# A change to a kernel

A Trainium2 kernel in raw Bass. Each change is traced through the code before it is run; then its result is given, and at the end why.

## The inputs

From the reference program:

~~~python
D_MODEL = 1024
BATCH = 1
SEQ = 512
DEPTH = 2
N_MIXERS = 2
S5_GROUP = 16
S5_GROUPS = D_MODEL // S5_GROUP
S5_STATE = 64
N_HEADS = 16
HEAD_DIM = D_MODEL // N_HEADS
IDX_HEADS = 8
IDX_DIM = 64
TOPK_MAX = 256
Q_BLOCK = 128
ROPE_THETA = 10000.0
D_FF = ((8 * D_MODEL // 3 + 255) // 256) * 256
N_S5 = (DEPTH + 1) // 2
N_DSA = DEPTH // 2
DSA_PROJ = 3 * D_MODEL + IDX_HEADS * IDX_DIM + IDX_DIM + IDX_HEADS
EPS = 1e-6
DEPTH_2 = 1
ATT_HEADS = 8
ATT_HEAD_DIM = 64
ATT_WIDTH = ATT_HEADS * ATT_HEAD_DIM
ATT_PATTERNS = ((128, 1), (512, 4), (2048, 16))
ATT_BLOCK = 128
SSD_HEADS = 8
SSD_HEAD_DIM = 64
SSD_WIDTH = SSD_HEADS * SSD_HEAD_DIM
SSD_GROUPS = 2
SSD_STATE = 128
SSD_CHUNK = 128
SSD_CONV_CH = SSD_WIDTH + 2 * SSD_GROUPS * SSD_STATE
DT_MIN = 0.001
DT_MAX = 0.1
LRU_WIDTH = 512
LRU_BLOCKS = 8
LRU_BLOCK_W = LRU_WIDTH // LRU_BLOCKS
LRU_C = 8.0
CONV_WIDTH = 4
D_MIX = ATT_WIDTH + SSD_WIDTH + LRU_WIDTH
NORM_EPS = 1e-6
SSD_NORM_EPS = 1e-5
def setup_inputs(seed=0):
    out = dict(first_inputs(seed))
    for name, value in second_inputs(seed + 1).items():
        if name != "x":
            out[name + "_2"] = value
    return out
def setup_inputs(seed=0):
    import zlib
    import numpy as np
    out = dict(_drawn_inputs(seed))
    spreads = {}
    factors = {'s5_lambda_re': 52.363,
     'dsa_q_norm': 8.0,
     'dsa_k_norm': 8.0,
     'ssd_conv_b_2': 5.132,
     'ssd_d_2': 4.4,
     'ssd_norm_2': 2.91,
     'lru_ba_2': 64.0,
     'lru_bx_2': 57.412,
     'lru_conv_b_2': 3.732,
     'norm_ffn_2': 3.263}
    for name, (base, spread) in spreads.items():
        noise = np.random.default_rng([zlib.crc32(name.encode()), seed]).standard_normal(out[name].shape)
        drawn = base * np.exp(spread * noise) if base else spread * noise
        out[name] = jnp.asarray(drawn.astype(out[name].dtype))
    for name, factor in factors.items():
        out[name] = (out[name] * factor).astype(out[name].dtype)
    return out
~~~

## The kernel

This version passes the check below. Parts that the changes do not touch are left out, as marked.

~~~python
import math
from contextlib import ExitStack
from itertools import count
import numpy as np
import concourse.bass as bass
from concourse import mybir
F32 = mybir.dt.float32
F32R = mybir.dt.float32r
ALU = mybir.AluOpType
ACT = mybir.ActivationFunctionType
AX_X = mybir.AxisListType.X
P = 128
D = 1024
T = 512
KT = D // P
TB = T // P
# ... lines 17 to 21 left out
NH, HD, IH = 16, 64, 8
TOPK = 128
SSD_EPS = 1e-5
AH, SH, SG, SN = 8, 8, 2, 128
XT, LT, CW = 8, 4, 4
# ... lines 27 to 30 left out
NC = T // CH
# ... lines 32 to 38 left out
R = 4
LOOK = 3
# ... lines 41 to 68 left out
def dilated_bias():
# ... lines 70 to 73 left out
    bias = -slopes[:, None, None] * dist + np.log(np.maximum(count, 1))
# ... lines 75 to 81 left out
PHASES = {"glu": 2 * KT, "gu0": 2 * FT, "down0": FT, "dsa": 4 * 7 + 1, "wo": KT, "gu1": 2 * FT, "down1": FT,
          "mix": 33, "out": 12, "gu2": 2 * FT, "down2": FT}
FIRST = dict(zip(PHASES, np.cumsum([0, *PHASES.values()]).tolist()))
N_UNITS = sum(PHASES.values())
def build(nc, d, out):
    ctx = ExitStack()
    with ctx:
        def sem(name):
            return ctx.enter_context(nc.semaphore(name))
        base = (nc.sbuf_base + 63) // 64 * 64
        end = nc.sbuf_usable_end
        def at(name, shape, offset, dt=F32):
            return nc.alloc_sbuf_tensor_at(name, [P, *shape], dt, offset=offset)
        KB = 1024
        RAW, HI, LO = base, base + 16 * KB, base + 32 * KB
        X = base + 48 * KB
        CST = X + 16 * KB
        SCR = CST + 4 * KB
        HT = SCR + 12 * KB
        BIGR = HT + 32 * KB
# ... lines 102 to 118 left out
        ps = ctx.enter_context(nc.psum_tensor("ps", [P, 8, T], F32))
        def const(name):
            return cst[:, CONST_AT[name]:CONST_AT[name] + CONST_WIDTH[name]]
        ident, ones, eps = const("ident"), const("ones"), const("eps")
        raw_landed = [sem(f"raw_landed{s}") for s in range(R)]
        hi_ready = sem("w_hi_ready")
        lo_ready = sem("w_lo_ready")
        unit_used = sem("unit_used")
        consts_landed = sem("consts_landed")
        def after(s, before=0):
            return lambda n: (s, n + before)
        def unit(k, it=None, per=R):
# ... lines 131 to 133 left out
        def load_units(sp, phase, view, after_head=None):
            n0, n = FIRST[phase], PHASES[phase]
            head = n % R if n0 else R
            def load(k, src, it=None):
                slot, number, _ = unit(k, it)
                if it is not None or k >= R:
                    sp.wait_ge(lo_ready, number - (R - 1))
                sp.dma_start(raw[slot][:], src).then_inc(raw_landed[slot], 16)
            for u in range(head):
                load(n0 + u, view[u])
            if after_head:
                after_head(sp)
            if n - head:
                with sp.Fori(0, (n - head) // R) as it:
                    for u in range(R):
                        load(n0 + head + u, view[bass.ds(it * R + (head + u), 1)].rearrange("a p n -> p (a n)"), it)
            assert (n - head) % R == 0
        def split_hi(act, k, it=None, per=R):
            if it is None and k >= N_UNITS:
                return
            slot, number, use = unit(k, it, per)
            act.wait_ge(raw_landed[slot], use * 16)
# ... lines 156 to 171 stand in the diff
            pe.matmul(o, wh, al, start=False, stop=False)
            return pe.matmul(o, wl, ah, start=False, stop=stop)
        def root_reciprocal(dve, out, m, t):
            dve.reciprocal(out, out)
# ... lines 176 to 187 left out
        braw = at("s5_b", [2, G * GH], RING + 1 * KB)
        craw = at("s5_c", [2, G * GH], RING + 9 * KB)
        bbar = at("s5_bbar", [2, G * GH], RING + 17 * KB)
        NT9 = (CH + 1) * G * 4
        pw = [at(f"s5_pw{n}", [CH + 1, G], RING + 25 * KB + NT9 * n) for n in range(7)]
        turn, pw_re, pw_im, pw_ims, pw_re2, pw_imn, wave = pw
# ... lines 194 to 228 left out
        S = {n: sem("s5_" + n) for n in (
# ... lines 230 to 233 left out
        toep_landed = [sem(f"s5_toep_landed{n}") for n in range(2)]
# ... lines 235 to 240 left out
        def s5_sync(sp):
# ... lines 242 to 249 left out
            def shift_taps(e, p, use):
                sp.wait_ge(S["conv_ready"], e + 1)
                sp.wait_ge(S["y_done"], e * 2 + 2)
# ... lines 253 to 267 left out
        def s5_gpsimd(pool):
# ... lines 269 to 299 left out
            def states_out(e, p):
                gs = bass.ds(e * QG, QG)
                pool.wait_ge(S["y_done"], e * 2 + 2)
# ... lines 303 to 321 left out
        def s5_scalar(act):
# ... lines 323 to 328 left out
            act.activation(small[:, 0, :], log_dt, ACT.Exp).then_inc(S["dt"], 1)
            act.wait_ge(S["turn"], 1)
# ... lines 331 to 347 left out
            act.activation(rstd5[:], sumsq[:], ACT.Sqrt, bias=eps, scale=1.0 / D).then_inc(S["std"], 1)
            act.drain().then_inc(S["prologue"], 1)
            def angles(e, p):
# ... lines 351 to 357 left out
                act.activation(cos_t[p][:], cos_t[p][:], ACT.Copy, scale=-2.0, bias=1.0).then_inc(S["half_ready"], 1)
# ... lines 359 to 361 left out
                act.wait_ge(S["y_done"], e * 2 + 2)
                act.activation(u_q[p][:], xs[:, bass.ds(e * QG, QG), :], ACT.Copy).then_inc(S["u_copied"], 1)
            def gelu(e, p):
# ... lines 365 to 369 left out
                act.activation(h_hi[:, bass.ds(e, 1), :], t32[p][:].unsqueeze(1), ACT.Copy).then_inc(S["yhi_ready"], 1)
# ... lines 371 to 384 left out
            def outputs(e):
                act.wait_ge(S["yT_ready"], e + 1)
                for b in range(QG // 4):
                    act.wait_ge(S["y_done"], e * 2 + (b + 5))
# ... lines 389 to 410 left out
        def s5_vector(dve):
# ... lines 412 to 438 left out
            dve.tensor_scalar(turn[:], turn[:], 0.5, -0.5, ALU.min, ALU.max).then_inc(S["turn"], 1)
# ... lines 440 to 452 left out
            a1, den, t0, t1, qr, qi, t2, t3 = (small[:, n, :] for n in range(5, 13))
# ... lines 454 to 505 left out
            def low(e, p):
                dve.wait_ge(S["yhi_ready"], e + 1)
                at_ = bass.ds(e, 1)
                dve.tensor_tensor(h_lo[:, at_, :], t32[p][:].unsqueeze(1), h_hi[:, at_, :].bitcast(F32), ALU.subtract)\
                    .then_inc(S["ylo_ready"], 1)
            def recurrence(e, p):
                dve.wait_ge(S["half_ready"], e + 3)
                dve.wait_ge(S["w_ready"], e + 3)
                n1 = NC - 1
# ... lines 515 to 517 left out
                dve.tensor_tensor(ztmp[:, :, 1:NC], wsw[:, :, 0:n1], sin_t[p][:, :, 1:NC], ALU.mult).then_inc(S["w_free"], 1)
# ... lines 519 to 525 left out
                dve.wait_ge(S["y_done"], e * 2 + 2)
# ... lines 527 to 553 left out
        def s5_tensor(pe):
# ... lines 555 to 585 left out
            def outputs(e, p, use, between=None):
# ... lines 587 to 598 left out
                for g in range(QG):
                    last = pe.matmul(out_of(g), zout[p][:, g, :], wout[p][:, g, :, :], start=False, stop=g % 4 == 3)
                    if g % 4 == 3:
                        last.then_inc(S["y_done"], 1)
# ... lines 603 to 625 left out
        class Gated:
            scaled = sem("gate_scaled")
            gate_done = sem("gate_done")
            pair_done = sem("pair_done")
            part_hi = sem("part_hi")
            out_ready = sem("pair_ready")
# ... lines 632 to 667 left out
        def ffn_scalar(act, ph):
            with act.Fori(0, ph.pairs // 2) as it:
                for jj in range(2):
# ... lines 671 to 673 left out
                    act.wait_ge(ph.scaled, it * 2 + (ph.before - KT + jj + 1))
# ... lines 675 to 678 left out
        def ffn_vector(dve, ph):
            with dve.Fori(0, ph.pairs // 2) as it:
                for jj in range(2):
                    k = FIRST[ph.name] + 2 * jj
                    dve.wait_ge(unit_used, done(unit(k, it)[1]))
                    dve.tensor_tensor(sq[jj][:], ps[:, 2 * jj, :], spread[:], ALU.mult).then_inc(ph.scaled, 1)
# ... lines 685 to 691 left out
                    dve.tensor_tensor(hid_lo[:, at_, :], t32[jj][:].unsqueeze(1), hid_hi[:, at_, :].bitcast(F32),
                                      ALU.subtract).then_inc(ph.out_ready, 1)
# ... lines 694 to 720 left out
        class Rows:
            tile_done = sem("rows_tile_done")
            x_ready = sem("rows_x_ready")
            sq_ready = sem("rows_sq_ready")
            acc_ready = sem("rows_acc_ready")
# ... lines 726 to 729 left out
        LAST = 2
        def rows_tensor(pe, ph, banks):
            n0, n = FIRST[ph.name], ph.k_tiles
            def products(k, kt, o, it=None, start=False, stop=False):
                slot = k % R
                cols = slice(o * P, (o + 1) * P)
                if it is None:
                    ah, al = ph.src_hi[:, kt, :], ph.src_lo[:, kt, :]
                else:
                    one = bass.ds(it * R + kt, 1)
                    ah, al = (s[:, one, :].rearrange("p a t -> p (a t)") for s in (ph.src_hi, ph.src_lo))
                return mm3(pe, ps[:, o, :], w_hi[slot][:, cols], w_lo[slot][:, cols], ah, al, start, stop)
            def whole(kt, it=None):
                _, number, _ = unit(n0 + kt, it)
                pe.wait_ge(lo_ready, number + 1)
                pe.wait_ge(*ph.in_ready((kt if it is None else it * R + kt) + 1))
                for o, wait in banks if kt == 0 and it is None else [(o, None) for o in range(KT)]:
                    if wait is not None:
                        pe.wait_ge(*wait)
                    last = products(n0 + kt, kt, o, it, start=(kt == 0 and it is None))
                last.then_inc(unit_used, 1)
            head = (n - R) % R or R
            for kt in range(head):
                whole(kt)
            if n - R > head:
                with pe.Fori(0, (n - R - head) // R) as it:
                    for kt in range(R):
                        whole(head + kt, it)
            for kt in range(n - R, n - LAST):
                whole(kt)
            pe.wait_ge(lo_ready, n0 + n)
            pe.wait_ge(*ph.in_ready(n))
            for o in range(KT):
                for kt in range(n - LAST, n):
                    last = products(n0 + kt, kt, o, stop=(kt == n - 1))
                last.then_inc(ph.tile_done, 1)
            pe.drain().then_inc(unit_used, LAST)
        def rows_scalar(act, ph, nm=None):
            n0, n = FIRST[ph.name], ph.k_tiles
# ... lines 769 to 817 left out
        class Norm:
            sum_ready = sem("norm_sum_ready")
            mean_ready = sem("norm_mean_ready")
            std_ready = sem("norm_std_ready")
            rstd_ready = sem("norm_rstd_ready")
            rstd_spread = sem("norm_spread")
            hi_done = sem("norm_hi_done")
            h_ready = sem("norm_h_ready")
# ... lines 826 to 850 left out
        def norm_high(act, nm, o):
            act.activation(h_hi[:, o, :], xT[:, o, :], ACT.Copy, scale=gain_of(nm, o)).then_inc(nm.hi_done, 1)
        def norm_low(dve, nm, o):
            dve.wait_ge(nm.hi_done, nm.before + o + 1)
            dve.scalar_tensor_tensor(h_lo[:, o, :], xT[:, o, :], gain_of(nm, o), h_hi[:, o, :].bitcast(F32), ALU.mult, ALU.subtract)\
                .then_inc(nm.h_ready, 1)
        def glu_norm_scalar(act, nm, ph):
            act.wait_ge(unit_used, done(FIRST[ph.name] + PHASES[ph.name] - 1))
            for o in range(KT):
                act.wait_ge(ph.pair_done, ph.before + o + 3)
                norm_high(act, nm, o)
# ... lines 862 to 877 stand in the diff
                self.p_ready = sem(name + "_p_ready")
# ... lines 879 to 1004 stand in the diff
            o6[0] += -(-4 * int(np.prod(shape)) // 32) * 32
            assert o6[0] <= end, name
            return at(name, shape, off)
        qT = dsabuf("qT", [KT, T])
        kT = dsabuf("kT", [KT, T])
        val = dsabuf("val", [TB, D])
        raw_off = o6[0]
        rawp = [dsabuf(f"rawp{n}", [TB, GROUP]) for n in range(2)]
        rope_off = o6[0]
        rope_a = dsabuf("rope_a", [2, GROUP])
        rope_b = dsabuf("rope_b", [2, GROUP])
        qi_off = o6[0]
        qiT = dsabuf("qiT", [IH // 2, T])
        kiT = dsabuf("kiT", [T])
        kin = dsabuf("kin", [TB, 2 * HD])
# ... lines 1020 to 1025 stand in the diff
        nmax = dsabuf("nmax", [TB * NH])
        den = dsabuf("den", [TB * NH])
# ... lines 1028 to 1035 stand in the diff
            "par_landed", "raw_ready", "sums_ready", "std_ready", "roped", "tr_ready", "tr_evac", "rem_copied", "wi_scale", "rem_turned", "rem_ready",
            "ki_ready", "val_ready", "idx_ready", "relu_ready", "relu_used")}
        att1 = Attention("att1", NH, qT, kT, val,
                         lambda tb, h: const("causal") if tb == 0 else score[tb][:, 0:(tb + 1) * P], pr, pt, nmax, den, h_hi, h_lo)
# ... lines 1040 to 1044 left out
        RAWBUF = {g: n % 2 for n, g in enumerate(ROT)}
        n_dsa = FIRST["dsa"] if "dsa" in FIRST else 0
        def end_of(g):
            return n_dsa + UNIT_OF[g] + (0 if g == REM else 3)
        def project_narrow(pe, w0, width, copied, buf):
            slot, number, _ = unit(w0)
            pe.wait_ge(lo_ready, number + 1)
            for kt in range(KT):
                cols = slice(kt * P, kt * P + width)
# ... lines 1054 to 1081 left out
        def dsa_tensor(pe, nm):
# ... lines 1083 to 1107 left out
            for n in range(3 * IH):
                tb, h = 1 + n // IH, n % IH
                rows = slice(HD * (h % 2), HD * (h % 2 + 1))
                keys = (tb + 1) * P
# ... lines 1112 to 1117 left out
            for g, last, before in ((K0, Q1, Q0), (K1, K0, Q1), (V0, K1, K0)):
                pe.wait_ge(A["raw_ready"], ROT.index(before) + 1)
                if before != Q0:
                    pe.wait_ge(A["tr_evac"], 5 + 4 * (ROT.index(before) - 1))
                def turn_before():
                    pe.wait_ge(A["raw_ready"], ROT.index(last) + 1)
                    transposes(before)
                proj(g, aside=turn_before)
            pe.wait_ge(A["raw_ready"], ROT.index(K1) + 1)
            pe.wait_ge(A["tr_evac"], 5 + 4 * ROT.index(K0))
# ... lines 1128 to 1131 left out
            pe.wait_ge(A["tr_evac"], 5 + 4 * ROT.index(K1))
            attn_tensor(pe, att1, banks_free=(A["val_ready"], 2))
        def dsa_scalar(act, nm):
# ... lines 1135 to 1154 left out
            def tr_out(g):
                n = ROT.index(g)
                first = 4 * n + (1 if n else 0)
                for c in range(4):
                    act.wait_ge(A["tr_ready"], first + c + 1)
                    o = {QI: qiT[:, c, :], Q0: qT[:, c, :], Q1: qT[:, 4 + c, :], K0: kT[:, c, :], K1: kT[:, 4 + c, :]}[g]
                    act.activation(o, ps[:, 4 * HALF_T[g] + c, :], ACT.Copy).then_inc(A["tr_evac"], 1)
# ... lines 1162 to 1170 left out
            act.activation(relu[1][0:HD + IH, :], ps[0:HD + IH, 4, :], ACT.Copy).then_inc(A["rem_copied"], 1)
# ... lines 1172 to 1184 left out
            act.activation(kiT[:], ps[:, 4, :], ACT.Copy).then_inc(A["tr_evac"], 1)
            for n in range(3 * IH):
                tb = 1 + n // IH
                keys = (tb + 1) * P
# ... lines 1189 to 1191 left out
                act.activation(relu[n % 2][:, 0:keys], ps[:, 4 + n % 2, 0:keys], ACT.Relu).then_inc(A["relu_ready"], 1)
# ... lines 1193 to 1201 left out
            for half, g in ((0, V0), (1, V1)):
# ... lines 1203 to 1207 left out
                for tb in range(TB):
                    last = act.activation(val[:, tb, half * GROUP:(half + 1) * GROUP], ps[:, 4 * HALF[g] + tb, :], ACT.Copy,
                                          scale=factor(tb))
                last.then_inc(A["val_ready"], 1)
            attn_scalar(act, att1)
        def dsa_vector(dve, nm):
# ... lines 1214 to 1238 left out
            def head_sums(g):
                dve.wait_ge(A["raw_ready"], ROT.index(g) + 1)
# ... lines 1241 to 1243 left out
            def head_norm(g):
                dve.wait_ge(A["std_ready"], ROT.index(g))
# ... lines 1246 to 1272 left out
            for n in range(3 * IH):
                tb, h = 1 + n // IH, n % IH
                keys = (tb + 1) * P
# ... lines 1276 to 1281 left out
            def select(rounds):
                def one():
                    for tb in range(1, TB):
                        dve.max(top8[:, tb - 1, :], score[tb][:, 0:(tb + 1) * P])
                    dve.drain()
                    for tb in range(1, TB):
                        s = score[tb][:, 0:(tb + 1) * P]
                        dve.match_replace(s, top8[:, tb - 1, :], s, TAKEN)
                    dve.drain()
# ... lines 1291 to 1309 left out
            attn_vector(dve, att1)
        o7 = [BIGR]
        def mixbuf(name, shape, dt=F32):
            off = o7[0]
            o7[0] += -(-4 * int(np.prod(shape)) // 32) * 32
            assert o7[0] <= end, name
            return at(name, shape, off, dt)
        v2 = mixbuf("v2", [TB, GROUP])
        conv_off = o7[0]
        convT = mixbuf("convT", [XT + LT, T])
        gqk_off = o7[0]
        gqkT = mixbuf("gqkT", [12, T])
# ... lines 1322 to 1327 stand in the diff
        lvec = mixbuf("lvec", [3, LT])
        svec = mixbuf("svec", [3, SH])
        sp8 = mixbuf("sp8", [6, LT])
        factors = mixbuf("factors", [T])
# ... lines 1332 to 1334 left out
        nmax2, den2 = mixbuf("nmax2", [TB * AH]), mixbuf("den2", [TB * AH])
        lmat_off = o7[0]
        lmat = mixbuf("lmat", [SH, P])
        r4, i4 = at("r4", [LT, T], bias_off), at("i4", [LT, T], bias_off + 8 * KB)
        a4 = at("a4", [LT, T], SCR)
        asq = [at(f"asq{n}", [T], SCR + 8 * KB + 2 * KB * n) for n in range(2)]
        H2 = HT + 24 * KB
        xdt, xdec, ysk0, ysk1, prev, junk = (at(n, [GROUP], SCR + 2 * KB * m)
                                             for m, n in enumerate(("xdt", "xdec", "ysk0", "ysk1", "prev", "junk")))
        ysk = [ysk0, ysk1]
# ... lines 1345 to 1352 stand in the diff
        gT = gqkT[:, 0:LT, :]
        dt_cols = gqkT[:, 0, :]
        q2T, k2T = gqkT[:, 4:8, :], gqkT[:, 8:12, :]
        M = {n: sem("mix_" + n) for n in (
            "par_landed", "bias_landed", "factors", "scaled", "tap_ready", "conv_done", "silu_ready", "copied", "gelu_ready", "z_ready", "v_ready",
# ... lines 1358 to 1360 left out
            "y_std", "y_done", "yT_ready", "l_hi")}
        att2 = Attention("att2", AH, q2T, k2T, v2, lambda tb, h: abias[:, h, (TB - 1 - tb) * P:T], pr2, pt2, nmax2, den2, mix_hi, mix_lo)
        n_mix = FIRST["mix"]
# ... lines 1364 to 1383 left out
        def mix_tensor(pe, nm):
# ... lines 1385 to 1410 left out
            def gates_of(j0):
                pe.wait_ge(M["conv_done"], 4 + j0 + 2)
                for j in range(j0, j0 + 2):
                    for which in range(2):
                        if j >= 2:
                            pe.wait_ge(M["lru_gates"], 2 * (j - 2) + which + 1)
# ... lines 1417 to 1486 left out
                for h in range(SH):
                    last = pe.matmul(ps[:, 7, h * HD:(h + 1) * HD], lmat[:, h, :], xdt[:, h * HD:(h + 1) * HD], start=True, stop=True)
                last.then_inc(M["yd_ps"], 1)
            pe.wait_ge(M["y_ready"], TB)
# ... lines 1491 to 1499 stand in the diff
        def mix_scalar(act, nm):
            def tap(index, b, n):
                w = convw[:, index, :].rearrange("p a k -> p (a k)")
                act.wait_ge(M["scaled"], n)
                act.activation(convT[:, index, :].rearrange("p a t -> p (a t)"), t32[b % 2][:], ACT.Identity,
                               bias=w[:, CW:CW + 1], scale=w[:, CW - 1:CW]).then_inc(M["tap_ready"], 1)
            def split(u):
                split_hi(act, n_mix + u + LOOK)
# ... lines 1508 to 1514 left out
            act.activation(factors[:], ps[:, 7, :], ACT.Copy).then_inc(M["factors"], 1)
            for b in range(4):
                tap(bass.ds(XT + b, 1), b, b + 1)
            def sigmoids(j0):
                for j in range(j0, j0 + 2):
                    for which in range(2):
                        act.wait_ge(M["lru_ps"], 2 * j + which + 1)
                        act.activation((r4, i4)[which][:, j, :], ps[:, 4 + 2 * (j % 2) + which, :], ACT.Sigmoid,
                                       bias=lvec[:, which, j:j + 1]).then_inc(M["lru_gates"], 1)
# ... lines 1524 to 1531 left out
            act.activation(dt_cols[0:SH, :], ps[0:SH, 4, :], ACT.Copy).then_inc(M["dt_copied"], 1)
            act.wait_ge(M["lru_small"], 1)
            act.activation(sp8[:, 0, :], sp8[:, 0, :], ACT.Exp, scale=-1.0).then_inc(M["lru_e"], 1)
            act.activation(svec[:, 1, :], svec[:, 1, :], ACT.Exp).then_inc(M["lru_e"], 1)
# ... lines 1536 to 1539 left out
            act.activation(dts[:, 2, :], dts[:, 1, :], ACT.Exp, scale=-1.0).then_inc(M["dt_sum"], 1)
# ... lines 1541 to 1555 left out
            act.activation(tot[:], ps[:, 5, 0:TB * SH], ACT.Copy).then_inc(M["acs_out"], 1)
# ... lines 1557 to 1567 left out
            act.activation(dtdec[:], dtdec[:], ACT.Exp).then_inc(M["dec_out"], 1)
# ... lines 1569 to 1576 left out
            def group_roots(c):
                act.wait_ge(M["y_ready"], c + 1)
                if c:
                    act.wait_ge(M["y_done"], c)
# ... lines 1581 to 1583 left out
                act.activation(gstd[:], gsum[:], ACT.Sqrt, bias=const("eps_ssd"), scale=1.0 / 256).then_inc(M["y_std"], 1)
            for c in range(TB):
# ... lines 1586 to 1590 left out
                act.activation(btok[:], ps[:, 1, 0:SG * SN], ACT.Copy).then_inc(M["b_out"], 1)
                split(TILE0 + j + 1)
                act.wait_ge(M["seg_ready"], c + 1)
                act.activation(lmat[:], lmat[:], ACT.Exp).then_inc(M["L_exp"], 1)
# ... lines 1595 to 1602 left out
            for m in range(4):
                act.wait_ge(M["yT_ready"], m + 1)
                act.activation(mix_hi[:, 4 + m, :], ps[:, 4 + m, :], ACT.Copy).then_inc(M["l_hi"], 1)
            for j in range(LT):
                act.activation(mix_hi[:, 8 + j, :], xT3[:, j, :], ACT.Copy).then_inc(M["l_hi"], 1)
        def mix_vector(dve, nm):
# ... lines 1609 to 1611 left out
            def taps(index, bank, n, number):
# ... lines 1613 to 1616 left out
                dve.tensor_tensor(x[:], ps[:, bank, :], factors[:], ALU.mult).then_inc(M["scaled"], 1)
# ... lines 1618 to 1669 left out
            dve.tensor_tensor(dtdec[:], tot[:], acs[:], ALU.subtract).then_inc(M["dec_in"], 1)
# ... lines 1671 to 1678 left out
            def heads(ap):
# ... lines 1680 to 1686 left out
            def group_norm(c):
# ... lines 1688 to 1695 left out
                last.then_inc(M["y_done"], 1)
# ... lines 1697 to 1699 left out
            for c in range(TB):
# ... lines 1701 to 1708 left out
                dve.tensor_tensor(heads(ysk[c % 2][:]), x, bc(svec[:, 2, :], 2, HD), ALU.mult).then_inc(M["x_out"], 1)
# ... lines 1710 to 1720 left out
                if c:
                    dve.wait_ge(M["yo_ps"], c)
                    dve.tensor_tensor(heads(xdec[:]), heads(ps[:, 1, :]), bc(eacs[:, hs], 2, HD), ALU.mult).then_inc(M["yo_out"], 1)
# ... lines 1724 to 1741 left out
            for m in range(8):
                dve.wait_ge(M["l_hi"], m + 1)
                src = ps[:, 4 + m, :] if m < 4 else xT3[:, m - 4, :]
                dve.tensor_tensor(mix_lo[:, 4 + m, :], src, mix_hi[:, 4 + m, :].bitcast(F32), ALU.subtract).then_inc(mix_in, 1)
# ... lines 1746 to 1751 left out
        mix_in = sem("mix_parts")
        norms, rows = count(), count()
# ... lines 1754 to 1769 left out
        wo = rows_of("wo", KT, h_hi, h_lo, att1.tiles_ready, hi_early=KT - LAST, lo_early=KT - LAST)
# ... lines 1771 to 1779 left out
        out_ready, out_landed = sem("out_ready"), sem("out_landed")
        def after_pairs(ph):
            n = ph.before + ph.pairs
            return [(o, None) for o in range(4, 7)] + [(0, (ph.pair_done, n + 1)), (1, None), (2, (ph.pair_done, n + 2)), (3, None), (7, None)]
        block = ctx.enter_context(nc.Block())
        @block.sync
        def _(sp):
# ... lines 1787 to 1791 left out
            load_units(sp, "wo", d["w_o"])
# ... lines 1793 to 1799 left out
                sp.wait_ge(out_ready, o + 1)
                sp.dma_start(out[:, o, :], xT[:, o, :]).then_inc(out_landed, 16)
            sp.wait_ge(out_landed, 16 * KT)
# ... lines 1803 to 1809 stand in the diff
            glu_scalar(act, glu)
            glu_norm_scalar(act, norm_f0, glu)
            norm_root(act, norm_f0)
# ... lines 1813 to 1818 left out
            rows_scalar(act, wo, norm_f1)
# ... lines 1820 to 1832 left out
        def _(dve):
# ... lines 1834 to 1845 left out
            rows_vector(dve, wo, norm_f1)
# ... lines 1847 to 1855 left out
        @block.tensor
        def _(pe):
            pe.sem_inc(unit_used, 1)
            s5_tensor(pe)
            gated_tensor(pe, glu)
# ... lines 1861 to 1867 stand in the diff
            rows_tensor(pe, w_out, [(o, None) for o in range(4)] + [(o, (mix_in, o - 3)) for o in range(4, KT)])
            gated_tensor(pe, gu2, norm_f2, (w_out.x_ready, w_out.before + 2))
            rows_tensor(pe, down2, after_pairs(gu2))
            norm_sums(pe, norm_end)
            norm_spread(pe, norm_end)
def kernel(**inputs):
    import concourse.bacc as bacc
    from concourse.bass_utils import run_bass_kernel_spmd
    i = {k: np.asarray(v) for k, v in inputs.items()}
# ... lines 1877 to 1880 left out
    def pairs(gate, value):
# ... lines 1882 to 1951 left out
~~~

## The check

Each version is built for the chip and then run in the instruction-level simulator with its race detector on. The run must end, and the outputs must be finite and agree with the reference within bounds. A version can fail by a data race, a semaphore race, a deadlock, NaN or inf, wrong values, a read of memory that it has not written, or a refusal by the build. The simulator fills memory that was never written with NaN and refuses most reads of bytes that still belong to an earlier tile. The race detector takes semaphore waits and drains, with what follows from them, as order. Queue order serves between TensorE's matmuls and transposes, except in the row-tile case below; on another engine it does not order a compute instruction's write after an earlier compute instruction's read, whatever the distance. It also counts as data races, when nothing orders them, two engines on one PSUM bank and 32-partition quadrant, reads included; two matmuls from different row tiles of one tiling mode into one bank and quadrant; and two Pool instructions in which different Q7 cores both read or both write the same 16 partitions, the cores being counted from each operand's start partition. A wait on an engine's compute instruction covers its earlier compute instructions. Most reads of SBUF or PSUM bytes last written under another tensor's name are refused, padding included.

## Change 1, to the kernel above

~~~diff
--- before.py
+++ after.py
@@ -156,16 +156,16 @@
             if it is not None or k >= R:
                 act.wait_ge(unit_used, number - (R - 2))
             act.activation(w_hi[slot][:], raw[slot][:], ACT.Copy).then_inc(hi_ready, 1)
-        def split_lo_all(pool):
+        def split_lo(pool, n0, n1):
             def one(k, it=None):
                 slot, number, _ = unit(k, it)
                 pool.wait_ge(hi_ready, number + 1)
                 pool.tensor_tensor(w_lo[slot][:], raw[slot][:], w_hi[slot][:].bitcast(F32), ALU.subtract)\
                     .then_inc(lo_ready, 1)
-            with pool.Fori(0, N_UNITS // R) as it:
+            with pool.Fori(0, (n1 - n0) // R) as it:
                 for k in range(R):
-                    one(k, it)
-            for k in range(N_UNITS // R * R, N_UNITS):
+                    one(n0 + k, it)
+            for k in range(n0 + (n1 - n0) // R * R, n1):
                 one(k)
         def mm3(pe, o, wh, wl, ah, al, start, stop):
             pe.matmul(o, wh, ah, start=start, stop=False)
@@ -862,16 +862,28 @@
         def glu_norm_vector(dve, nm):
             for o in range(KT):
                 norm_low(dve, nm, o)
-        BLOCKS = [3, 2, 0, 1]
         P_AT = {3: 0, 2: 4 * P, 0: 7 * P, 1: 8 * P}
-        L_AT = {3: (0, 0), 2: (1, 0), 0: (1, 3 * P), 1: (2, 0)}
-        T_AT = {0: (3, 0), 1: (4, 0), 3: (4, 3 * P), 2: (5, 0)}
-        PT_AT = {kb: (bank - 3) * T + c for kb, (bank, c) in T_AT.items()}
         N_P = P * TB * (TB + 1) // 2
-        PR_BUFS, PT_BUFS = 3, 2
+        PR_BUFS, PIECES = 6, 5
+        LOGITS = [(0, 3), (1, 3), (0, 2), (1, 2), (0, 1), (1, 0), (1, 1), (0, 0)]
+        L_AT = {(0, 3): (0, 0), (1, 3): (1, 0), (0, 2): (2, 0), (0, 0): (2, 3 * P), (1, 2): (3, 0), (1, 0): (3, 3 * P),
+                (0, 1): (4, 0), (1, 1): (4, 2 * P)}
+        MASKS = [(0, 3), (1, 3), (1, 2), (1, 0), (0, 2), (0, 0), (0, 1), (1, 1)]
+        NTH_MASK = {which: n + 1 for n, which in enumerate(MASKS)}
+        BANK_FULL = {bank: max(n + 1 for n, which in enumerate(LOGITS) if L_AT[which][0] == bank) for bank in range(5)}
+        BANK_READ = {bank: max(NTH_MASK[which] for which in LOGITS if L_AT[which][0] == bank) for bank in range(5)}
+        TURNED = [[(0, 0, tb) for tb in range(4)],
+                  [(0, 1, 1), (0, 1, 2), (0, 1, 3), (0, 3, 3)],
+                  [(0, 2, 2), (0, 2, 3), (1, 2, 2), (1, 2, 3)],
+                  [(1, 0, tb) for tb in range(4)],
+                  [(1, 1, 1), (1, 1, 2), (1, 1, 3), (1, 3, 3)]]
+        PT_AT = {(0, 0): (0, 0), (0, 1): (1, 0), (0, 3): (1, 3 * P), (0, 2): (2, 0), (1, 2): (2, 2 * P),
+                 (1, 0): (3, 0), (1, 1): (4, 0), (1, 3): (4, 3 * P)}
+        PV_BANK, T_BANK = 5, 6
         class Attention:
             def __init__(self, name, heads, qT, kT, val, mask, pr, pt, nmax, den, hi, lo):
                 self.heads, self.qT, self.kT, self.val, self.mask = heads, qT, kT, val, mask
+                self.pairs = heads // 2
                 self.pr, self.pt, self.nmax, self.den, self.hi, self.lo = pr, pt, nmax, den, hi, lo
                 self.L_ready = sem(name + "_L_ready")
                 self.masked = sem(name + "_masked")
@@ -879,126 +891,164 @@
                 self.r_ready = sem(name + "_r_ready")
                 self.scaled = sem(name + "_scaled")
                 self.pT_ready = sem(name + "_pT_ready")
-                self.pt_out = sem(name + "_pt_out")
+                self.pt_dve = sem(name + "_pt_dve")
+                self.pt_act = sem(name + "_pt_act")
                 self.pv_done = sem(name + "_pv_done")
                 self.o_hi = sem(name + "_o_hi")
                 self.o_done = sem(name + "_o_done")
             def tiles_ready(self, n):
-                return self.o_done, 2 * n
+                return self.o_done, n
+            def piece_out(self, j, k):
+                return (self.pt_act, 2 * j + k // 2 + 1) if k % 2 else (self.pt_dve, 3 * j + k // 2 + 1)
+            def probs(self, j, s):
+                return self.pr[(2 * j + s) % PR_BUFS]
         def attn_tensor(pe, a, banks_free=None):
-            def logits(h):
-                rows = slice(HD * (h % 2), HD * (h % 2 + 1))
-                for k, tb in enumerate(BLOCKS):
-                    bank, c = L_AT[tb]
-                    if h and tb != 0:
-                        pe.wait_ge(a.masked, TB * (h - 1) + {3: 1, 2: 3, 1: 4}[tb])
+            def logits(j, these):
+                for n in these:
+                    s, tb = LOGITS[n]
+                    rows = slice(HD * s, HD * (s + 1))
+                    bank, c = L_AT[s, tb]
+                    if j:
+                        pe.wait_ge(a.masked, 8 * (j - 1) + BANK_READ[bank])
                     keys = (tb + 1) * P
-                    last = pe.matmul(ps[:, bank, c:c + keys], a.qT[rows, h // 2, tb * P:(tb + 1) * P], a.kT[rows, h // 2, 0:keys],
-                                     start=True, stop=True)
-                    if tb != 2:
-                        last.then_inc(a.L_ready, 1)
-            def turn(h):
-                pe.wait_ge(a.scaled, h + 1)
-                for bank, kbs in ((3, (0,)), (4, (1, 3)), (5, (2,))):
-                    if h:
-                        pe.wait_ge(a.pt_out, 3 * (h - 1) + bank - 2)
-                    for kb in kbs:
-                        for tb in range(kb, TB):
-                            c = T_AT[kb][1] + (tb - kb) * P
-                            p = P_AT[tb] + kb * P
-                            last = pe.transpose(ps[:, bank, c:c + P], a.pr[h % PR_BUFS][:, p:p + P], ident)
-                    last.then_inc(a.pT_ready, 1)
-            def values(h):
-                pe.wait_ge(a.pt_out, 3 * (h + 1))
-                if h >= 2:
-                    pe.wait_ge(a.o_done, h - 1)
-                for kb in range(TB):
-                    n = T - kb * P
-                    last = pe.matmul(ps[:, 6 + h % 2, kb * P:T], a.val[:, kb, (h // 2) * P:(h // 2 + 1) * P],
-                                     a.pt[h % PT_BUFS][:, PT_AT[kb]:PT_AT[kb] + n], start=(kb == 0), stop=(kb == TB - 1))
+                    pe.matmul(ps[:, bank, c:c + keys], a.qT[rows, j, tb * P:(tb + 1) * P], a.kT[rows, j, 0:keys],
+                              start=True, stop=True).then_inc(a.L_ready, 1)
+            def turn(j, k):
+                n = PIECES * j + k
+                if n >= 2:
+                    pe.wait_ge(*a.piece_out((n - 2) // PIECES, (n - 2) % PIECES))
+                for m, (s, kb, tb) in enumerate(TURNED[k]):
+                    p = P_AT[tb] + kb * P
+                    last = pe.transpose(ps[:, T_BANK + n % 2, m * P:(m + 1) * P], a.probs(j, s)[:, p:p + P], ident)
+                last.then_inc(a.pT_ready, 1)
+            def values(j):
+                def product(s, kb, start, stop):
+                    k, c = PT_AT[s, kb]
+                    n, h = T - kb * P, 2 * j + s
+                    return pe.matmul(ps[HD * s:HD * (s + 1), PV_BANK, kb * P:T], a.val[:, kb, h * HD:(h + 1) * HD],
+                                     a.pt[k][:, c:c + n], start=start, stop=stop)
+                pe.wait_ge(*a.piece_out(j, 2))
+                pe.wait_ge(*a.piece_out(j, 3))
+                if j:
+                    pe.wait_ge(a.o_done, j)
+                for kb in (0, 2):
+                    for s in range(2):
+                        product(s, kb, kb == 0, False)
+                pe.wait_ge(*a.piece_out(j, 4))
+                for kb in (1, 3):
+                    for s in range(2):
+                        last = product(s, kb, False, kb == 3)
                 last.then_inc(a.pv_done, 1)
-            logits(0)
-            logits(1)
+            logits(0, range(4))
             if banks_free is not None:
                 pe.wait_ge(*banks_free)
+            logits(0, range(4, 8))
+            logits(1, range(8))
+            for j in range(a.pairs):
+                more = j + 2 < a.pairs
+                pe.wait_ge(a.scaled, TB * (2 * j + 1))
+                turn(j, 0)
+                turn(j, 1)
+                if more:
+                    logits(j + 2, (0, 1))
+                pe.wait_ge(a.scaled, TB * (2 * j + 2))
+                turn(j, 2)
+                if more:
+                    logits(j + 2, (2, 3))
+                turn(j, 3)
+                if more:
+                    logits(j + 2, (4, 5))
+                turn(j, 4)
+                if more:
+                    logits(j + 2, (6, 7))
+                values(j)
+        def attn_scalar(act, a):
+            def exps(j, s, blocks):
+                h = 2 * j + s
+                for tb in blocks:
+                    act.wait_ge(a.masked, 8 * j + NTH_MASK[s, tb])
+                    p, n = a.probs(j, s)[:, P_AT[tb]:P_AT[tb] + (tb + 1) * P], h * TB + tb
+                    last = act.activation(p, p, ACT.Exp, bias=a.nmax[:, n:n + 1], scale=-1.0, accum_out=a.den[:, n:n + 1])
+                return last
+            def turned_out(j, k):
+                if j and k == 1:
+                    act.wait_ge(a.pv_done, j)
+                n = PIECES * j + k
+                act.wait_ge(a.pT_ready, n + 1)
+                act.activation(a.pt[k][:], ps[:, T_BANK + n % 2, :], ACT.Copy).then_inc(a.pt_act, 1)
+            def high(j):
+                act.wait_ge(a.pv_done, j + 1)
+                act.activation(a.hi[:, j, :], ps[:, PV_BANK, :], ACT.Copy).then_inc(a.o_hi, 1)
+            for s in range(2):
+                exps(0, s, (3, 2, 1, 0)).then_inc(a.p_ready, 1)
+            for j in range(a.pairs):
+                more = j + 1 < a.pairs
+                if j:
+                    high(j - 1)
+                turned_out(j, 1)
+                if more:
+                    exps(j + 1, 0, (3, 2))
+                turned_out(j, 3)
+                if more:
+                    exps(j + 1, 0, (1, 0)).then_inc(a.p_ready, 1)
+                    exps(j + 1, 1, (3, 2, 1, 0)).then_inc(a.p_ready, 1)
+            high(a.pairs - 1)
+        def attn_gpsimd(pool, a):
             for h in range(a.heads):
-                turn(h)
-                if h + 2 < a.heads:
-                    logits(h + 2)
-                if h:
-                    values(h - 1)
-            values(a.heads - 1)
-        def attn_scalar(act, a):
-            def block(tb):
-                return slice(P_AT[tb], P_AT[tb] + (tb + 1) * P)
-            def exps(h):
-                for k, tb in enumerate(BLOCKS):
-                    act.wait_ge(a.masked, TB * h + k + 1)
-                    p, n = a.pr[h % PR_BUFS][:, block(tb)], h * TB + tb
-                    last = act.activation(p, p, ACT.Exp, bias=a.nmax[:, n:n + 1], scale=-1.0, accum_out=a.den[:, n:n + 1])
-                last.then_inc(a.p_ready, 1)
-            def scale(h):
-                act.wait_ge(a.r_ready, h + 1)
-                for tb in BLOCKS:
-                    p, n = a.pr[h % PR_BUFS][:, block(tb)], h * TB + tb
-                    last = act.activation(p, p, ACT.Copy, scale=a.den[:, n:n + 1])
-                last.then_inc(a.scaled, 1)
-            def high(h):
-                act.wait_ge(a.pv_done, h + 1)
-                rows = slice(HD * (h % 2), HD * (h % 2 + 1))
-                act.activation(a.hi[rows, h // 2, :], ps[rows, 6 + h % 2, :], ACT.Copy).then_inc(a.o_hi, 1)
-            exps(0)
-            scale(0)
-            exps(1)
-            for h in range(a.heads):
-                if h + 1 < a.heads:
-                    scale(h + 1)
-                if h >= 2:
-                    high(h - 2)
-                if h + 2 < a.heads:
-                    exps(h + 2)
-            high(a.heads - 2)
-            high(a.heads - 1)
+                pool.wait_ge(a.r_ready, h + 1)
+                for tb in (3, 2, 1, 0):
+                    p, n = a.pr[h % PR_BUFS][:, P_AT[tb]:P_AT[tb] + (tb + 1) * P], h * TB + tb
+                    pool.tensor_scalar(p, p, a.den[:, n:n + 1], None, ALU.mult).then_inc(a.scaled, 1)
         def attn_vector(dve, a):
-            def masks(h):
-                if h >= PR_BUFS:
-                    dve.wait_ge(a.pT_ready, 3 * (h - PR_BUFS + 1))
-                for tb in BLOCKS:
-                    bank, c = L_AT[tb]
+            def masks(j, these):
+                for i in these:
+                    s, tb = MASKS[i]
+                    if i < 2 and 2 * j + s >= PR_BUFS:
+                        dve.wait_ge(a.pT_ready, PIECES * (j - PR_BUFS // 2 + 1))
+                    bank, c = L_AT[s, tb]
+                    h = 2 * j + s
                     keys, n = (tb + 1) * P, h * TB + tb
-                    dve.wait_ge(a.L_ready, 3 * h + bank + 1)
-                    dve.tensor_tensor_reduce(out=a.pr[h % PR_BUFS][:, P_AT[tb]:P_AT[tb] + keys], in0=ps[:, bank, c:c + keys],
+                    dve.wait_ge(a.L_ready, 8 * j + BANK_FULL[bank])
+                    dve.tensor_tensor_reduce(out=a.probs(j, s)[:, P_AT[tb]:P_AT[tb] + keys], in0=ps[:, bank, c:c + keys],
                                              in1=a.mask(tb, h), scale=-(HD ** -0.5), scalar=3e38, op0=ALU.add, op1=ALU.min,
                                              accum_out=a.nmax[:, n:n + 1]).then_inc(a.masked, 1)
-            def reciprocals(h):
+            def reciprocals(j, s):
+                h = 2 * j + s
                 dve.wait_ge(a.p_ready, h + 1)
                 r = a.den[:, h * TB:(h + 1) * TB]
                 dve.reciprocal(r, r).then_inc(a.r_ready, 1)
-            def turned_out(h):
-                if h >= PT_BUFS:
-                    dve.wait_ge(a.pv_done, h - PT_BUFS + 1)
-                for k in range(3):
-                    n = T if k < 2 else N_P - 2 * T
-                    dve.wait_ge(a.pT_ready, 3 * h + k + 1)
-                    dve.tensor_copy(a.pt[h % PT_BUFS][:, k * T:k * T + n], ps[:, 3 + k, 0:n]).then_inc(a.pt_out, 1)
-            def low(h):
-                dve.wait_ge(a.o_hi, h + 1)
-                rows = slice(HD * (h % 2), HD * (h % 2 + 1))
-                dve.tensor_tensor(a.lo[rows, h // 2, :], ps[rows, 6 + h % 2, :], a.hi[rows, h // 2, :].bitcast(F32), ALU.subtract)\
-                    .then_inc(a.o_done, 1)
-            masks(0)
-            reciprocals(0)
-            masks(1)
-            for h in range(a.heads):
-                if h + 1 < a.heads:
-                    reciprocals(h + 1)
-                turned_out(h)
-                if h + 2 < a.heads:
-                    masks(h + 2)
-                if h >= 2:
-                    low(h - 2)
-            low(a.heads - 2)
-            low(a.heads - 1)
+            def turned_out(j, k):
+                if j and k == 0:
+                    dve.wait_ge(a.pv_done, j)
+                n = PIECES * j + k
+                dve.wait_ge(a.pT_ready, n + 1)
+                dve.tensor_copy(a.pt[k][:], ps[:, T_BANK + n % 2, :]).then_inc(a.pt_dve, 1)
+            def low(j):
+                dve.wait_ge(a.o_hi, j + 1)
+                dve.tensor_tensor(a.lo[:, j, :], ps[:, PV_BANK, :], a.hi[:, j, :].bitcast(F32), ALU.subtract).then_inc(a.o_done, 1)
+            masks(0, range(8))
+            masks(1, range(4))
+            reciprocals(0, 0)
+            masks(1, range(4, 8))
+            reciprocals(0, 1)
+            for j in range(a.pairs):
+                more, next_ = j + 2 < a.pairs, j + 1 < a.pairs
+                turned_out(j, 0)
+                if j:
+                    low(j - 1)
+                if more:
+                    masks(j + 2, (0, 1))
+                turned_out(j, 2)
+                if more:
+                    masks(j + 2, (2, 3))
+                if next_:
+                    reciprocals(j + 1, 0)
+                turned_out(j, 4)
+                if more:
+                    masks(j + 2, (4, 5, 6, 7))
+                if next_:
+                    reciprocals(j + 1, 1)
+            low(a.pairs - 1)
         o6 = [BIGR]
         def dsabuf(name, shape, parts=P):
             off = o6[0]
@@ -1020,6 +1070,7 @@
         rope = dsabuf("rope", [2, TB, HD])
         hgain = dsabuf("hgain", [2, HD])
         rtab = dsabuf("rtab", [2, 2, TB, HD])
+        wi_off = o6[0]
         wi = dsabuf("wi", [TB, IH])
         hsum, hstd, htmp = (dsabuf(n, [TB * 8]) for n in ("hsum", "hstd", "htmp"))
         kisum, kistd, kitmp = (dsabuf(n, [TB]) for n in ("kisum", "kistd", "kitmp"))
@@ -1028,8 +1079,8 @@
         top8 = dsabuf("top8", [3, 8])
         hsq = at("hsq", [TB, GROUP], rope_off)
         pr = [at(f"pr{n}", [N_P], raw_off + 4 * N_P * n) for n in range(PR_BUFS)]
-        pt = [at(f"pt{n}", [N_P], raw_off + 4 * N_P * (PR_BUFS + n)) for n in range(PT_BUFS)]
-        assert raw_off + 4 * N_P * (PR_BUFS + PT_BUFS) <= qi_off + 8 * KB
+        pt = [at(f"pt{n}", [T], raw_off + 4 * N_P * PR_BUFS + 2 * KB * n) for n in range(PIECES)]
+        assert raw_off + 4 * N_P * PR_BUFS + 2 * KB * PIECES <= wi_off
         score = [None] + [at(f"score{n}", [T], SCR + 2 * KB * (1 + n)) for n in range(3)]
         relu = [at(f"relu{n}", [T], SCR + 8 * KB + 2 * KB * n) for n in range(2)]
         A = {n: sem("dsa_" + n) for n in (
@@ -1322,6 +1373,7 @@
         z2 = mixbuf("z2", [TB, GROUP])
         bias_off = o7[0]
         abias = mixbuf("abias", [AH, T])
+        gates_off = o7[0]
         gates = mixbuf("gates", [LT, 2, P])
         normw = mixbuf("normw", [GROUP])
         convw = mixbuf("convw", [XT + LT, CW + 1])
@@ -1345,8 +1397,10 @@
         btok_off = o7[0]
         btok = mixbuf("btok", [SG * SN])
         assert btok_off == lmat_off + 4 * KB
-        pr2 = [at(f"pr2_{n}", [N_P], o) for n, o in enumerate((SCR, SCR + 4 * N_P, H2))]
-        pt2 = [at(f"pt2_{n}", [N_P], o) for n, o in enumerate((gqk_off, lmat_off))]
+        bc_off = conv_off + 8 * KB
+        pr2 = [at(f"pr2_{n}", [N_P], o) for n, o in enumerate((SCR, SCR + 4 * N_P, H2, bc_off, gqk_off, gates_off))]
+        pt2 = [at(f"pt2_{n}", [T], o)
+               for n, o in enumerate((lmat_off, lmat_off + 2 * KB, H2 + 4 * N_P, bc_off + 4 * N_P, gqk_off + 4 * N_P))]
         mix_hi = at("mix_hi", [12, T], HT, F32R)
         mix_lo = at("mix_lo", [12, T], conv_off, F32R)
         xT3 = convT[:, XT:XT + LT, :]
@@ -1491,9 +1545,10 @@
             pe.wait_ge(M["copied"], PER_CHUNK * TB)
             pe.wait_ge(M["lru_done"], 1)
             attn_tensor(pe, att2)
-            pe.wait_ge(att2.o_done, AH)
+            pe.wait_ge(M["y_done"], TB)
             for m in range(4):
-                pe.wait_ge(M["y_done"], TB)
+                if 4 + m == PV_BANK:
+                    pe.wait_ge(att2.o_done, AH // 2)
                 for c in range(TB):
                     last = pe.transpose(ps[:, 4 + m, c * P:(c + 1) * P], z2[:, c, m * P:(m + 1) * P], ident)
                 last.then_inc(M["yT_ready"], 1)
@@ -1803,7 +1858,11 @@
         @block.gpsimd
         def _(pool):
             s5_gpsimd(pool)
-            split_lo_all(pool)
+            split_lo(pool, 0, FIRST["wo"] + LOOK)
+            attn_gpsimd(pool, att1)
+            split_lo(pool, FIRST["wo"] + LOOK, FIRST["out"] + LOOK)
+            attn_gpsimd(pool, att2)
+            split_lo(pool, FIRST["out"] + LOOK, N_UNITS)
         @block.scalar
         def _(act):
             s5_scalar(act)
@@ -1861,7 +1920,7 @@
             gated_tensor(pe, gu0, norm_f0)
             rows_tensor(pe, down0, after_pairs(gu0))
             dsa_tensor(pe, norm_m1)
-            rows_tensor(pe, wo, [(o, None) for o in range(6)] + [(o, (att1.o_done, NH - 7 + o)) for o in (6, 7)])
+            rows_tensor(pe, wo, [(o, None) for o in range(KT) if o != PV_BANK] + [(PV_BANK, (att1.o_done, NH // 2))])
             gated_tensor(pe, gu1, norm_f1, (wo.x_ready, wo.before + 2))
             rows_tensor(pe, down1, after_pairs(gu1))
             mix_tensor(pe, norm_m2)
~~~

### Trace

1. The hunks in order.
- `split_lo(pool, n0, n1)`: ranged form; `w_lo`, `hi_ready`, `lo_ready`.
- Tables: logits in banks 0–4, PV in bank 5, transposes in banks 6/7; six `pr`, five `pt`.
- `Attention`: `pt_dve`, `pt_act` replace `pt_out`; `o_done` counts pairs.
- `attn_tensor`, `attn_scalar`, `attn_vector` work on head pairs; new `attn_gpsimd` scales `pr` and increments `scaled` per block.
- `wi_off`, `pr`/`pt` placement and its assert.
- `gates_off`, `bc_off`, `pr2`/`pt2` overlays.
- `mix_tensor` tail: `o_done` wait only for bank 5.
- Pool program interleaves `split_lo` and `attn_gpsimd`.
- `wo` bank list: bank 5 last.

2. Space. The assert needs 4·1280·6 + 2048·5 = 40960 bytes. With GROUP = 512 (two halves fill `val`'s 1024 columns), `raw_off` to `wi_off` holds `rawp` 16384, `rope_a/b` 8192, `qiT` 8192, `kiT` 2048, `kin` 2048, `rope` 2048, `hgain` 512, `rtab` 4096, in all 43520. The assert holds with 2560 bytes over.

3. `split_lo`. With FT = 2816/128 = 22, `FIRST["wo"]` = 111, `FIRST["out"]` = 218, `N_UNITS` = 296. Range 0–114 runs 28 trips and then 112, 113. Range 114–221 runs 26 trips and then 218–220. Range 221–296 runs 18 trips and then 293–295. Every unit is split once, in order. Does Pool stall before `attn_gpsimd`? It needs `hi_ready` ≥ 114 before ScalarE enters `attn_scalar`. The `split_hi` calls of `dsa_scalar` and the body of `unit` are left out.

4. Operands. `pool.tensor_scalar(p, p, a.den[...])` touches SBUF only, all operands start at partition 0, and the four blocks are disjoint columns, so each core keeps its own 16 partitions. `r_ready` ≥ h+1 orders it after the reciprocal, which waited on `p_ready`. In `values`, the output `ps[HD*s:HD*(s+1), 5, ...]` has K = 128 and M = 64. The two `start=True` matmuls (kb = 0) cover quadrants 0–1 and 2–3. The Trainium skill, "PSUM — Partial Sum Buffer", states that the clearing of written-bits covers only the quadrants written, so the two sums are independent. kb = 0 covers all 512 columns, and later kb add.

5. Logits, by row tile. `rows = slice(HD * s, HD * (s + 1))`: s = 0 reads `qT`/`kT` from partition 0, s = 1 from partition 64, both with K = 64 and M = 128. These are two row tiles of one tiling mode, each writing all four quadrants. Pair j = 0 issues:
- n=0 (0,3): bank 0; n=1 (1,3): bank 1
- n=2 (0,2): bank 2, columns 0:384; n=3 (1,2): bank 3, columns 0:384
- n=4 (0,1): bank 4, columns 0:256, row tile 0
- n=5 (1,0): bank 3, columns 384:512
- n=6 (1,1): bank 4, columns 256:512, row tile 64
- n=7 (0,0): bank 2, columns 384:512

Bank 2 receives only s = 0 and bank 3 only s = 1 within a pair. Bank 4 receives both, through `(0, 1): (4, 0), (1, 1): (4, 2 * P)`.

6. Does anything order n=4 before n=6? Both come from `logits(0, range(4, 8))`. The only wait in the loop is under `if j:`, which is false for j = 0. The `banks_free` wait stands before n=4. n=4 increments `L_ready`, but TensorE never waits on `L_ready`, and no drain is issued. The matmul between them, n=5, is in bank 3 and gives no order, and the step from n=4 to n=6 crosses row tiles within bank 4, where queue order does not count. The same PSUM page of the Trainium skill says that different row tiles must not access one bank together, that software has to synchronise them, and that disjoint columns do not separate accesses. The check counts this pair as a data race. For j = 1 both waits are `masked` ≥ 8, met by pair 0's masks, which says nothing about n=4 of pair 1. In the loop, `turn(j, 4)` lies between them and waits on `piece_out(j, 2)`, a copy that VectorE issues before any mask of bank 4 for pair j+2. Within one attention, the old code crossed row tiles in a bank only behind `pe.wait_ge(a.masked, ...)`. Finding: two unordered matmuls of different row tiles in bank 4, first in `att1`, pair 0.

7. Masks against TensorE. `BANK_FULL` = {0:1, 1:2, 2:8, 3:6, 4:7} and `BANK_READ` = {0:1, 1:2, 2:6, 3:4, 4:8}. VectorE reads a bank after its last writer, for example (1,2) in bank 3 at `L_ready` ≥ 8j+6. TensorE rewrites after the last reader, for example bank 2 of pair 7 at `masked` ≥ 48+6. Buffer reuse: j = 3 waits on `pT_ready` ≥ 5, all transposes of pair 0; j = 7 waits on 25, pair 4, which uses the same buffers 2 and 3. Closed by those waits.

8. Transposes. Piece n goes to bank 6 + n%2 after `piece_out` of n−2. For j=0, k=3 that is `pt_act` ≥ 1; for j=1, k=0 (n=5, bank 7) it is piece (0,3), `pt_act` ≥ 2; for j=7, k=4 it is `pt_dve` ≥ 23. Pieces 0 and 1 are s = 0, behind `scaled` ≥ 4(2j+1); piece 2 onward lies behind 4(2j+2). `PT_AT` agrees with `TURNED`: (1,2) sits at piece 2, column 256, width 256. Rewrites of `pt` follow `pv_done` ≥ j on both copying engines. Bank 5 runs TensorE, `high`, `low`, and then `o_done` ≥ j frees it.

9. A cycle? `masks(j+2, (2,3))` needs logits n=5, issued after `turn(j,3)`, which needs ScalarE's piece (j,1), issued after `high(j-1)`; none of these waits on later VectorE work. `reciprocals(j+1, 0)` precedes `turned_out(j, 4)` and needs `exps(j+1, 0)`, whose masks were issued on trip j−1. The printed waits form no cycle.

10. Remaining places. Bank 3 is now written before `banks_free`; `HALF` and `HALF_T` are left out. `pr2[3]` with `pt2[3]` takes 7168 bytes from `bc_off`, below `xT3` at 16 KiB and above `mix_lo` tiles 0–3. `pr2[5]` is 5120 bytes over `gates` (4096) and the first 1024 bytes of `normw`; the body of `group_norm` and its place relative to `attn_vector` are left out. In the tails, banks 6/7 are free through the `piece_out` waits of the last `values`, bank 4 through `scaled`, and bank 5 through `o_done` ≥ pairs. `tiles_ready(n)` matches one increment per pair.

11. Weighing. The build shows no refusal in the printed lines, and no deadlock appears. The bank 4 pair of step 6 lacks an order on every schedule and is met at the start of the first attention, ahead of the overlays in `att2`. The forecast is a data race between the (0,1) and (1,1) logits matmuls in PSUM bank 4.

Verdict before the run: it fails with a data race (chance of passing: 14 in 100).

### Result

The version failed with a data race.

~~~text
PsumBankConflict: PSUM bank conflict (core 0): PE WRITE(ps) and the earlier PE WRITE(ps) both use PSUM bank 4, partitions 0-31, and nothing orders them: the earlier instruction is PE instruction #3249 and engine PE is only synchronized with PE instructions through #3244. PSUM collision: two Tensor Engine matmuls from different row tiles (stationary operands at SBUF partitions 0 and 64, tiling mode 64x128) write the same PSUM bank quadrant (partitions 0-127 and 0-127) without ordering. The PE array runs different row tiles of one tiling mode concurrently; on trn2 this is NRT error 1004 (PSUM_COLLISION) at 4 or more fp32 columns per matmul and silently wrong sums at 1-2 columns.
Prior Instruction I-7531 :  PE Matmult wait:S[dsa_val_ready]>=2 out=[dt.float32@ps_set+2048:[[4096, 128], [1, 256]]] in=[dt.float32@kT_130_set:[[4096, 64], [1, 256]], dt.float32@qT_129_set+128:[[4096, 64], [1, 128]]] start_tensor_calc=True stop_tensor_calc=True tile_size=(64, 128) tile_position=(0, 0)  update:S[att1_L_ready]++1
Current Instruction I-7533 :  PE Matmult out=[dt.float32@ps_set+2304:[[4096, 128], [1, 256]]] in=[dt.float32@kT_130_set+262144:[[4096, 64], [1, 256]], dt.float32@qT_129_set+262272:[[4096, 64], [1, 128]]] start_tensor_calc=True stop_tensor_calc=True tile_size=(64, 128) tile_position=(64, 0)  update:S[att1_L_ready]++1
~~~

## Trying a fix

Step 6 found this fault. I-7531 is n=4, `(0, 1)` at tile_position (0, 0); I-7533 is n=6, `(1, 1)` at (64, 0), both in bank 4. No sixth logits bank is free, so the repair tried here makes TensorE wait for n=4's completion.

~~~diff
--- before.py
+++ after.py
@@ -911,4 +911,6 @@
                     if j:
                         pe.wait_ge(a.masked, 8 * (j - 1) + BANK_READ[bank])
+                    if (s, tb) == (1, 1):
+                        pe.wait_ge(a.L_ready, 8 * j + n)
                     keys = (tb + 1) * P
                     pe.matmul(ps[:, bank, c:c + keys], a.qT[rows, j, tb * P:(tb + 1) * P], a.kT[rows, j, 0:keys],
~~~

Before n=6, `L_ready` must reach 8j+6, the count of every logits matmul issued so far, so n=4 has completed in both attentions and every pair. No uncounted increment precedes the wait, and everything counted is already issued, so it adds no cycle. Banks 2 and 3 stay on one row tile each. The main risk is a fault hidden later, in the `att2` overlays or the left-out `w_out` waits. Chance of passing: 74 in 100.

The patched version passed the check.

The pass confirms that the added wait cures the fault; the patched version was not run on a chip. `8 * j + n` is 8j+6, so (1,1) waits for n=5 as well as n=4; 8j+5 would have covered n=4, as matmuls complete in program order. The patch gives up the overlap of (1,1) with (0,1) and keeps the five-bank layout. The bank waits of `w_out` on `mix_in` are printed, against the forecast's wording; what stands behind its `ph.in_ready` is left out, and that part of the risk could not be read.

## Why change 1 failed

The rule stands in the Trainium skill, "PSUM — Partial Sum Buffer": different row tiles must not access one bank at the same time, and software has to order them. Before the change, within one attention a head took over a bank from the other row tile only behind `pe.wait_ge(a.masked, ...)`. A chip would be harmed: at 256 columns per matmul, the skill page gives `PSUM_COLLISION`, status 1004.

The trace in hindsight. Step 6 decided it, on the table of step 5. Its remark that for j = 1 `masked` ≥ 8 says nothing about n=4 holds, as does its remark on `turn(j, 4)`. Step 9 holds too: the patched version adds only a wait on matmuls already issued. Steps 3 and 10 rested on left-out lines (`unit`, `HALF`, `HALF_T`, `group_norm`), and step 2 inferred GROUP. The patched version keeps the early bank 3 write, the `pr2[5]` overlay on `normw` and the ranged `split_lo`, which settles those doubts for the check only. The runs showed no second fault.

To carry over. When matmuls of different row tiles of one tiling mode, such as K = 64 operands that start at partitions 0 and 64, are packed into PSUM, list the writers of each bank by row tile. Where two row tiles write one bank and quadrant, even in disjoint columns, look for a TensorE wait or drain between them that implies the earlier matmul's completion.
